# A change to a kernel

A Trainium2 kernel in Tile. Each change is traced through the code before it is run; then its result is given, and at the end why.

## The inputs

From the reference program:

~~~python
D_MODEL = 1024
BATCH = 1
SEQ = 2048
DEPTH = 1
MLA_HEADS = 8
Q_LORA_RANK = 256
KV_LORA_RANK = 256
QK_NOPE_DIM = 64
QK_ROPE_DIM = 32
V_HEAD_DIM = 64
ROPE_THETA = 10000.0
Q_BLOCK = 128
SWA_HEADS = 8
SWA_KV_HEADS = 2
SWA_HEAD_DIM = 64
WINDOW = 128
BAND_BLOCK = 128
MIX_WIDTH = MLA_HEADS * V_HEAD_DIM + SWA_HEADS * SWA_HEAD_DIM
IN_SPLITS = (Q_LORA_RANK, KV_LORA_RANK, QK_ROPE_DIM,
             SWA_HEADS * SWA_HEAD_DIM, SWA_KV_HEADS * SWA_HEAD_DIM, SWA_KV_HEADS * SWA_HEAD_DIM)
IN_WIDTH = sum(IN_SPLITS)
D_FF = 2816
CONV_WIDTH = 3
LN_EPS = 1e-5
RMS_EPS = 1e-6
DEEPNORM_ALPHA = (2.0 * DEPTH) ** 0.25
DEEPNORM_BETA = (8.0 * DEPTH) ** -0.25
NEG_BIG = -1e30
kernel_name = "hybrid_mla_swa_convffn_deepnorm"
_drawn_inputs = setup_inputs
def setup_inputs(seed: int = 0) -> dict:
    key = jax.random.key(seed)
    ks = jax.random.split(key, 20)
    f32 = jnp.float32
    def nrm(k, shape, scale):
        return jax.random.normal(k, shape, f32) * scale
    x = jax.random.normal(ks[0], (BATCH, SEQ, D_MODEL), f32)
    positions = jnp.broadcast_to(jnp.arange(SEQ, dtype=jnp.int32)[None, :], (BATCH, SEQ))
    return {
        "x": x,
        "positions": positions,
        "w_in": nrm(ks[1], (D_MODEL, IN_WIDTH), D_MODEL ** -0.5),
        "q_norm_g": 1.0 + nrm(ks[2], (Q_LORA_RANK,), 0.02),
        "w_q_b": nrm(ks[3], (Q_LORA_RANK, MLA_HEADS * (QK_NOPE_DIM + QK_ROPE_DIM)), Q_LORA_RANK ** -0.5),
        "kv_norm_g": 1.0 + nrm(ks[4], (KV_LORA_RANK,), 0.02),
        "w_kv_b": nrm(ks[5], (KV_LORA_RANK, MLA_HEADS * (QK_NOPE_DIM + V_HEAD_DIM)), KV_LORA_RANK ** -0.5),
        "swa_sinks": nrm(ks[6], (SWA_HEADS,), 0.5),
        "w_o": nrm(ks[7], (MIX_WIDTH, D_MODEL), MIX_WIDTH ** -0.5) * DEEPNORM_BETA,
        "ln1_g": 1.0 + nrm(ks[8], (D_MODEL,), 0.02),
        "ln1_b": nrm(ks[9], (D_MODEL,), 0.02),
        "w_up": nrm(ks[10], (D_MODEL, 2 * D_FF), D_MODEL ** -0.5),
        "conv_w": nrm(ks[11], (CONV_WIDTH, 1, 2 * D_FF), CONV_WIDTH ** -0.5),
        "conv_b": nrm(ks[12], (2 * D_FF,), 0.02),
        "w_down": nrm(ks[13], (D_FF, D_MODEL), D_FF ** -0.5) * DEEPNORM_BETA,
        "ln2_g": 1.0 + nrm(ks[14], (D_MODEL,), 0.02),
        "ln2_b": nrm(ks[15], (D_MODEL,), 0.02),
    }
def setup_inputs(seed=0):
    import zlib
    import numpy as np
    out = dict(_drawn_inputs(seed))
    spreads = {}
    factors = {'q_norm_g': 8.0,
     'kv_norm_g': 8.0,
     'swa_sinks': 21.689,
     'ln1_g': 2.852,
     'ln1_b': 2.734,
     'conv_b': 6.418,
     'ln2_g': 8.252,
     'ln2_b': 8.231}
    for name, (base, spread) in spreads.items():
        noise = np.random.default_rng([zlib.crc32(name.encode()), seed]).standard_normal(out[name].shape)
        drawn = base * np.exp(spread * noise) if base else spread * noise
        out[name] = __import__('jax').numpy.asarray(drawn.astype(out[name].dtype))
    for name, factor in factors.items():
        out[name] = (out[name] * factor).astype(out[name].dtype)
    return out
~~~

## The kernel

This version passes the check below. Parts that the changes do not touch are left out, as marked.

~~~python
import math
from contextlib import ExitStack
import numpy as np
import concourse.bacc as bacc
import concourse.bass as bass
import concourse.tile as tile
from concourse import mybir
from concourse.bass_utils import run_bass_kernel_spmd
from concourse.masks import make_identity
F32 = mybir.dt.float32
F32R = mybir.dt.float32r
I32 = mybir.dt.int32
AF = mybir.ActivationFunctionType
ALU = mybir.AluOpType
AX = mybir.AxisListType
PSUM = bass.MemoryType.PSUM
DRAM = bass.MemoryType.DRAM
P = 128
S = 2048
D = 1024
NT = S // P
KD = D // P
RQ = 256
RKV = 256
H = 8
NOPE = 64
ROPE = 32
HR = ROPE // 2
DQ = NOPE + ROPE
DV = 64
SH = 8
SKV = 2
SD = 64
W = 128
DFF = 2816
NF = DFF // P
W_IN = 1312
ALPHA = 2.0 ** 0.25
LN_EPS = 1e-5
RMS_EPS = 1e-6
MASKED = 2.56e32
def c12(v):
    m, e = math.frexp(v)
    return math.ldexp(round(m * 4096.0), e - 12)
class Kern:
    def __init__(self, tc, a, out):
        self.tc, self.nc, self.a, self.out = tc, tc.nc, a, out
    def rsqrt(self, pool, v, n, tag):
        nc = self.nc
        y = pool.tile([P, n], F32, name=tag + "y")
        nc.gpsimd.tensor_tensor(y, v, self.mhalf[:, 0:1].to_broadcast([P, n]) if n > 1 else self.mhalf[:, 0:1], op=ALU.pow)
        t = pool.tile([P, n], F32, name=tag + "t")
        nc.vector.tensor_mul(t, y, y)
        nc.vector.tensor_mul(t, t, v)
        nc.vector.tensor_scalar(t, t, -0.5, 1.5, op0=ALU.mult, op1=ALU.add)
        nc.vector.tensor_mul(y, y, t)
        return y
    def mm3(self, out, n, lhs, rhs):
        nc = self.nc
        for k in range(n):
            for i, (l, r) in enumerate(((0, 0), (0, 1), (1, 0))):
                nc.tensor.matmul(out, lhsT=lhs(k, l), rhs=rhs(k, r),
                                 start=(k == 0 and i == 0), stop=(k == n - 1 and i == 2))
    def consts(self, pool):
        nc = self.nc
        self.ident = pool.tile([P, P], F32, name="ident")
        make_identity(nc, self.ident)
        self.mhalf = pool.tile([P, 1], F32, name="mhalf")
        nc.gpsimd.memset(self.mhalf, -0.5)
    def positions(self, pool, tmp, ps):
        nc, a = self.nc, self.a
        pos_c = tmp.tile([NT, P], I32, name="pos_c")
        nc.sync.dma_start(out=pos_c, in_=a["positions"].rearrange("b (t p) -> (b t) p", p=P))
        part = tmp.tile([NT, 2, P], I32, name="pos_part")
        nc.vector.tensor_single_scalar(part[:, 0], pos_c, 16, op=ALU.arith_shift_right)
        nc.vector.tensor_single_scalar(part[:, 1], pos_c, 0xFFFF, op=ALU.bitwise_and)
        partf = tmp.tile([NT, 2, P], F32, name="pos_partf")
        nc.vector.tensor_copy(partf, part)
        pp = ps.tile([P, 512], F32, name="T")
        for i in range(2):
            nc.tensor.transpose(out=pp[:, i * NT:(i + 1) * NT], in_=partf[:, i], identity=self.ident[0:NT, 0:NT])
        self.pcol = pool.tile([P, 2, NT], F32, name="pcol")
# ... lines 83 to 85 left out
        invt = tmp.tile([P, HR], F32, name="invt")
        for f in range(HR):
            nc.gpsimd.memset(invt[:, f:f + 1], float(inv[f]))
        pos = tmp.tile([P, NT], F32, name="posf")
        nc.vector.scalar_tensor_tensor(pos, self.pcol[:, 0], 65536.0, self.pcol[:, 1], op0=ALU.mult, op1=ALU.add)
        sh = [P, NT, HR]
        ang = tmp.tile(sh, F32, name="ang")
# ... lines 93 to 96 left out
        for _ in range(4):
# ... lines 98 to 100 left out
        kh = tmp.tile(sh, F32, name="kh")
        nc.vector.tensor_scalar(kh, ang, 1.0 / (two_pi * 4096.0), magic, op0=ALU.mult, op1=ALU.add)
        nc.vector.tensor_scalar(kh, kh, magic, 4096.0, op0=ALU.subtract, op1=ALU.mult)
        r = tmp.tile(sh, F32, name="angr")
# ... lines 105 to 107 left out
        kl = tmp.tile(sh, F32, name="kl")
# ... lines 109 to 118 left out
        self.sin = pool.tile(sh, F32, name="sin")
        nc.scalar.activation(self.sin, r, AF.Sin)
        ra = tmp.tile(sh, F32, name="ra")
        stt(ra, r, -1.0, r, op0=ALU.mult, op1=ALU.max)
        nc.vector.tensor_scalar(ra, ra, -1.0, math.pi / 2, op0=ALU.mult, op1=ALU.add)
        self.cos = pool.tile(sh, F32, name="cos")
        nc.scalar.activation(self.cos, ra, AF.Sin)
    def phase1(self):
        nc, tc, a = self.nc, self.tc, self.a
        with ExitStack() as st:
            pool = lambda name, bufs, **k: st.enter_context(tc.tile_pool(name=name, bufs=bufs, **k))
# ... lines 130 to 135 left out
            wi = [cst.tile([P, KD, W_IN], F32R, name=f"wi{i}") for i in range(2)]
            wsrc = w_in.rearrange("(k p) c -> p k c", p=P)
            wq = [cst.tile([P, 2, H * DQ], F32R, name=f"wq{i}") for i in range(2)]
            wkv = [cst.tile([P, 2, H * 128], F32R, name=f"wkv{i}") for i in range(2)]
            gcol = cst.tile([P, 4], F32, name="gcol")
            sink = cst.tile([P, SH], F32, name="sink")
            sink8 = cst.tile([P, SH], F32, name="sink8")
            def split(hi, lo, src):
                nc.scalar.copy(hi, src)
                nc.vector.tensor_sub(lo, src, hi.bitcast(F32))
            xts = {}
            def load_x(n):
                xts[n] = io.tile([P, D], F32, name="x_nat", bufs=2)
                nc.sync.dma_start(out=xts[n], in_=x[0, n * P:(n + 1) * P, :])
            with tc.tile_pool(name="p1w", bufs=2) as wst, tc.tile_pool(name="p1pos", bufs=1) as tmp:
                load_x(0)
                for pi, (c0, n, d0) in enumerate(((0, 256, 0), (256, 256, 256), (544, 256, 512), (800, 256, 768),
                                                  (512, 32, 1024), (1056, 256, 1056))):
                    stg = wst.tile([P, KD, 256], F32, name="wstg")
# ... lines 155 to 160 left out
                g_t = wst.tile([4, P], F32, name="g_t", bufs=1)
                nc.scalar.dma_start(out=g_t[0:2], in_=a["q_norm_g"].rearrange("(k p) -> k p", p=P))
                nc.scalar.dma_start(out=g_t[2:4], in_=a["kv_norm_g"].rearrange("(k p) -> k p", p=P))
                gp = psT.tile([P, 512], F32, name="T")
                nc.tensor.transpose(out=gp[:, 0:4], in_=g_t, identity=self.ident[0:4, 0:4])
                nc.vector.tensor_copy(gcol, gp[:, 0:4])
                for nm, ws, g0, n in (("w_q_b", wq, 0, H * DQ), ("w_kv_b", wkv, 2, H * 128)):
                    stg = wst.tile([P, 2, 1024], F32, name="wstg")
# ... lines 169 to 177 left out
            kT = cst.tile([P, SKV, 6, P], F32R, name="kT")
            qTs, vSs = {}, {}
            def project(n):
# ... lines 181 to 184 left out
                for hf in range(2):
                    xTh.append([io.tile([P, 4, P], F32R, name=f"xT{i}", bufs=3) for i in range(2)])
                    t = psT.tile([P, 512], F32, name="T")
# ... lines 188 to 194 left out
                pc = psM.tile([P, 512], F32, name="M")
                self.mm3(pc, KD, xT, lambda k, i: wi[i][:, k, 0:512])
                pq = psM.tile([P, 512], F32, name="M")
                self.mm3(pq, KD, xT, lambda k, i: wi[i][:, k, 512:1024])
                pk = psM.tile([P, 512], F32, name="M")
                self.mm3(pk[:, 0:288], KD, xT, lambda k, i: wi[i][:, k, 1024:1312])
                cn = sm.tile([P, 512], F32, name="cn", bufs=1)
                ss = sm.tile([P, 2], F32, name="ss")
# ... lines 203 to 209 left out
                qs = sm.tile([P, 512], F32, name="qs", bufs=1)
                nc.scalar.copy(qs.rearrange("p (j g d) -> p g j d", j=4, g=2), pq.rearrange("p (g j d) -> p g j d", g=2, j=4))
                kk = sm.tile([P, 256], F32, name="kk", bufs=2)
                nc.scalar.copy(kk, pk[:, 32:288])
                rp = sm.tile([P, 9, 2, HR], F32, name="rp", bufs=1)
                nc.scalar.copy(rp[:, 8].rearrange("p i f -> p (i f)"), pk[:, 0:32])
                t = psT.tile([P, 512], F32, name="T")
                nc.tensor.transpose(out=t[:, 0:P], in_=kk[:, 0:P], identity=self.ident)
                khi = sm.tile([P, P], F32R, name="khi", bufs=1)
# ... lines 219 to 225 left out
                vS = sm.tile([P, SKV, 2, SD], F32R, name="vS", bufs=4)
# ... lines 227 to 230 left out
                qh = io.tile([P, SH, P], F32R, name="qh", bufs=2)
                ql = io.tile([P, 4, P], F32R, name="ql", bufs=2)
                t = psT.tile([P, 512], F32, name="T")
# ... lines 234 to 243 left out
                t = psT.tile([P, 512], F32, name="T")
                for j in range(4):
                    nc.tensor.transpose(out=t[:, j * P:(j + 1) * P], in_=cn[:, j * P:(j + 1) * P], identity=self.ident)
                cT = [sm.tile([P, 4, P], F32R, name=f"cT{i}", bufs=1) for i in range(2)]
# ... lines 248 to 250 left out
                nats = [big.tile([P, 4, 256], F32, name="nat", bufs=2) for _ in range(2)]
                for j in range(2):
                    q = psM.tile([P, 512], F32, name="M")
                    self.mm3(q[:, 0:384], 2, lambda k, i: cT[i][:, k], lambda k, i: wq[i][:, k, j * 384:(j + 1) * 384])
                    qv = q[:, 0:384].rearrange("p (h c) -> p h c", h=4)
                    nc.scalar.copy(nats[j][:, :, 0:NOPE], qv[:, :, 0:NOPE])
                    nc.vector.tensor_copy(rp[:, 4 * j:4 * j + 4].rearrange("p h i f -> p h (i f)"), qv[:, :, NOPE:DQ])
                for j in range(2):
                    kv = psM.tile([P, 512], F32, name="M")
                    self.mm3(kv, 2, lambda k, i: cT[i][:, 2 + k], lambda k, i: wkv[i][:, k, j * 512:(j + 1) * 512])
                    kvv = kv.rearrange("p (h i d) -> p h i d", h=4, i=2)
                    cp = nc.scalar.copy if j == 0 else nc.vector.tensor_copy
                    cp(nats[j][:, :, 96:160], kvv[:, :, 0])
                    cp(nats[j][:, :, 192:256], kvv[:, :, 1])
                sh = [P, 9, 2, HR]
                rc = sm.tile(sh, F32, name="rc", bufs=1)
                rs = sm.tile(sh, F32, name="rs", bufs=1)
                gt = nc.gpsimd.tensor_tensor
                r18 = lambda v: v.rearrange("p h i f -> p (h i) f")
                gt(r18(rc), r18(rp), self.cos[:, n:n + 1, :].to_broadcast([P, 18, HR]), op=ALU.mult)
                gt(r18(rs), r18(rp), self.sin[:, n:n + 1, :].to_broadcast([P, 18, HR]), op=ALU.mult)
                kr = sm.tile([P, 1, ROPE], F32, name="kr", bufs=2)
                gt(kr[:, :, 0:HR], rc[:, 8:9, 0], rs[:, 8:9, 1], op=ALU.subtract)
                gt(kr[:, :, HR:ROPE], rs[:, 8:9, 0], rc[:, 8:9, 1], op=ALU.add)
                for j in range(2):
                    hs = slice(4 * j, 4 * j + 4)
                    nat = nats[j]
                    gt(nat[:, :, NOPE:NOPE + HR], rc[:, hs, 0], rs[:, hs, 1], op=ALU.subtract)
                    gt(nat[:, :, NOPE + HR:DQ], rs[:, hs, 0], rc[:, hs, 1], op=ALU.add)
                    nc.gpsimd.tensor_copy(nat[:, :, 160:192], kr.to_broadcast([P, 4, ROPE]))
                    nc.sync.dma_start(out=self.qkv[hs, n * P:(n + 1) * P, :].rearrange("h t c -> t h c"), in_=nat)
            def window(n):
                qh, ql = qTs.pop(n)
                lo, hi = max(0, n - 1), min(NT, n + 2)
                nb = hi - lo
                nk = nb * P
                ks = slice(lo * P, hi * P)
                dist = sm.tile([P, 384], F32, name="dist", bufs=2)
                d = dist[:, 0:nk]
                pw = sm.tile([P, 2, 384], F32, name="pw", bufs=1)
                nc.sync.dma_start(out=pw[:, :, 0:nk], in_=self.prow[:, ks].unsqueeze(0).to_broadcast([P, 2, nk]))
                nc.vector.tensor_scalar(d, pw[:, 0, 0:nk], self.pcol[:, 0, n:n + 1], 65536.0, op0=ALU.subtract, op1=ALU.mult)
                nc.vector.scalar_tensor_tensor(d, pw[:, 1, 0:nk], self.pcol[:, 1, n:n + 1], d, op0=ALU.subtract, op1=ALU.add)
                nc.vector.scalar_tensor_tensor(d, d, -1.0, d, op0=ALU.mult, op1=ALU.max)
                if n > 0:
                    nc.gpsimd.affine_select(out=dist[:, 0:P], in_=dist[:, 0:P], pattern=[[1, P]], compare_op=ALU.is_ge,
                                            fill=MASKED, base=0, channel_multiplier=-1)
                if n < NT - 1:
                    nc.gpsimd.affine_select(out=dist[:, nk - P:nk], in_=dist[:, nk - P:nk], pattern=[[-1, P]],
                                            compare_op=ALU.is_ge, fill=MASKED, base=0, channel_multiplier=1)
                sl = slice(lo % 4, lo % 4 + nb)
                for g in range(SKV):
                    s = big.tile([P, 4, 384], F32, name="s", bufs=2)
                    mx = sm.tile([P, 4], F32, name="mx")
                    for j in range(4):
                        hq = g * 4 + j
                        r = slice(g * 64, g * 64 + 64)
                        sp = psS.tile([P, 512], F32, name="Sp")
                        nc.tensor.matmul(sp[:, 0:nk], lhsT=qh[:, hq], rhs=kT[:, g, sl], start=True, stop=False)
                        nc.tensor.matmul(sp[:, 0:nk], lhsT=ql[r, j], rhs=kT[r, g, sl], start=False, stop=True)
                        slope = 2.0 ** (-(g * 4 + j + 1))
                        nc.vector.scalar_tensor_tensor(s[:, j, 0:nk], d, -8.0 * slope, sp[:, 0:nk], op0=ALU.mult, op1=ALU.add)
                    nc.vector.reduce_max(mx, s[:, :, 0:nk], axis=AX.X)
                    hs = slice(g * 4, g * 4 + 4)
                    nm = sm.tile([P, 4], F32, name="nm")
                    nc.vector.tensor_max(nm, mx, sink8[:, hs])
                    nc.vector.tensor_scalar(nm, nm, -0.125, 1.0, op0=ALU.mult, op1=ALU.mult)
                    es = sm.tile([P, 4], F32, name="es")
                    nc.vector.tensor_add(es, sink[:, hs], nm)
                    nc.scalar.activation(es, es, AF.Exp)
                    sums = sm.tile([P, 4], F32, name="sums")
                    for j in range(4):
                        nc.scalar.activation(s[:, j, 0:nk], s[:, j, 0:nk], AF.Exp, bias=nm[:, j:j + 1], scale=0.125,
                                             accum_out=sums[:, j:j + 1])
                    nc.vector.tensor_add(sums, sums, es)
                    rec = sm.tile([P, 4], F32, name="rec")
                    nc.vector.reciprocal(rec, sums)
                    for j in range(4):
                        nc.gpsimd.tensor_scalar(s[:, j, 0:nk], s[:, j, 0:nk], rec[:, j:j + 1], 1.0, op0=ALU.mult, op1=ALU.mult)
                    ov = psM.tile([P, 512], F32, name="M")
                    for b in range(nb):
                        t = psT.tile([P, 512], F32, name="T")
                        for j in range(4):
                            nc.tensor.transpose(out=t[:, j * P:(j + 1) * P], in_=s[:, j, b * P:(b + 1) * P], identity=self.ident)
                        pT = [sm.tile([P, 512], F32R, name=f"pT{i}", bufs=2) for i in range(2)]
                        nc.scalar.copy(pT[0], t)
                        nc.vector.tensor_sub(pT[1], t, pT[0].bitcast(F32))
                        vb = vSs[lo + b][:, g].rearrange("p i d -> p (i d)")
                        for i in range(2):
                            nc.tensor.matmul(ov, lhsT=vb, rhs=pT[i], start=(b == 0 and i == 0), stop=(b == nb - 1 and i == 1))
                    up = sm.tile([64, 512], F32, name="ovu", bufs=1)
                    nc.scalar.copy(up, ov[64:128])
                    oT = sm.tile([64, 4, P], F32, name="oT", bufs=1)
                    nc.vector.tensor_add(oT.rearrange("p h t -> p (h t)"), ov[0:64], up)
                    r0 = H * DV + g * 256
                    nc.scalar.dma_start(out=self.mixT[r0:r0 + 256, n * P:(n + 1) * P].rearrange("(h d) t -> d h t", d=64), in_=oT)
            for n in range(NT):
                project(n)
                if n >= 1:
                    window(n - 1)
            window(NT - 1)
    def phase2(self):
        nc, tc = self.nc, self.tc
        scale = DQ ** -0.5
        CH = 512
        BPC = CH // P
        with ExitStack() as st:
            pool = lambda name, bufs, **k: st.enter_context(tc.tile_pool(name=name, bufs=bufs, **k))
            natp = pool("a_nat", 2)
            kp = pool("a_k", 2)
            vp = pool("a_v", 2)
            pp = pool("a_p", 3)
            ptp = pool("a_pt", 5)
            sm = pool("a_s", 4)
            psS = pool("aS", 2, space=PSUM)
            psT = pool("aT", 3, space=PSUM)
            psO = pool("aO", 1, space=PSUM)
            heads = {}
            def load_head(h):
                hd = heads[h] = {}
                hd["nat"] = [natp.tile([P, 4, 256], F32, name="nat2", bufs=5) for _ in range(4)]
                for c in range(4):
                    eng = nc.sync if c % 2 == 0 else nc.scalar
                    eng.dma_start(out=hd["nat"][c], in_=self.qkv[h, c * 512:(c + 1) * 512, :].rearrange("(t p) c -> p t c", p=P))
                hd["kT"] = [kp.tile([DQ, S], F32R, name=f"kT{i}") for i in range(2)]
                hd["qT"] = [[None, None] for _ in range(4)]
                hd["v"] = vp.tile([P, NT, 2, DV], F32R, name="v2")
            def prep(h, c):
                hd = heads[h]
                nat = hd["nat"][c]
                hd["qT"][c] = [kp.tile([DQ, 512], F32R, name=f"qT{i}", bufs=5) for i in range(2)]
                cs = slice(c * 512, (c + 1) * 512)
                for w in (1, 0):
                    t = psT.tile([P, 512], F32, name="T")
                    for j in range(4):
                        nc.tensor.transpose(out=t[0:DQ, j * P:(j + 1) * P], in_=nat[:, j, w * DQ:(w + 1) * DQ], identity=self.ident)
                    o = [v[:, cs] for v in hd["kT"]] if w else hd["qT"][c]
                    nc.scalar.copy(o[0], t[0:DQ])
                    nc.vector.tensor_sub(o[1], t[0:DQ], o[0].bitcast(F32))
                vs = hd["v"][:, c * 4:c * 4 + 4]
                nc.gpsimd.tensor_scalar(vs[:, :, 0], nat[:, :, 192:256], 1.0, 1.0, op0=ALU.mult, op1=ALU.mult)
                nc.gpsimd.tensor_tensor(vs[:, :, 1], nat[:, :, 192:256], vs[:, :, 0].bitcast(F32), op=ALU.subtract)
            state = {}
            def scores(h, b):
                hd = heads[h]
                c, j = divmod(b, 4)
                q = [v[:, j * P:(j + 1) * P] for v in hd["qT"][c]]
                p = pp.tile([P, S], F32, name="p")
                mx = sm.tile([P, 2], F32, name="mx")
                sps = []
                for hf in range(2):
                    sp = psS.tile([P, 1024], F32, name="Sp")
                    for cc in range(2):
                        k0 = hf * 1024 + cc * 512
                        for i, (l, r) in enumerate(((0, 0), (0, 1), (1, 0))):
                            nc.tensor.matmul(sp[:, cc * 512:(cc + 1) * 512], lhsT=q[l], rhs=hd["kT"][r][:, k0:k0 + 512],
                                             start=(i == 0), stop=(i == 2))
                    nc.vector.reduce_max(mx[:, hf:hf + 1], sp, axis=AX.X)
                    sps.append(sp)
                nm = sm.tile([P, 1], F32, name="nm")
                nc.vector.tensor_scalar(nm, mx[:, 0:1], mx[:, 1:2], -scale, op0=ALU.max, op1=ALU.mult)
                sums = sm.tile([P, 2], F32, name="sums")
                for hf in range(2):
                    nc.scalar.activation(p[:, hf * 1024:(hf + 1) * 1024], sps[hf], AF.Exp, bias=nm, scale=scale,
                                         accum_out=sums[:, hf:hf + 1])
                rec = sm.tile([P, 1], F32, name="rec")
                nc.vector.tensor_add(rec, sums[:, 0:1], sums[:, 1:2])
                nc.vector.reciprocal(rec, rec)
                for hf in range(2):
                    ps = p[:, hf * 1024:(hf + 1) * 1024]
                    nc.gpsimd.tensor_scalar(ps, ps, rec, 1.0, op0=ALU.mult, op1=ALU.mult)
                state[h, b] = p
            pts = {}
            def transposes(h, b):
                c, j = divmod(b, BPC)
                p = state.pop((h, b))
                for g in range(4):
                    if j == 0:
                        pts[h, c, g] = [ptp.tile([P, 4, CH], F32R, name=f"pt{i}") for i in range(2)]
                    t = psT.tile([P, 512], F32, name="T")
                    for i in range(4):
                        kt = g * 4 + i
                        nc.tensor.transpose(out=t[:, i * P:(i + 1) * P], in_=p[:, kt * P:(kt + 1) * P], identity=self.ident)
                    tv = t.rearrange("p (k q) -> p k q", k=4)
                    o = [v[:, :, j * P:(j + 1) * P] for v in pts[h, c, g]]
                    nc.scalar.copy(o[0], tv)
                    nc.vector.tensor_sub(o[1], tv, o[0].bitcast(F32))
            outs = {}
            def values(h, c, g):
                if g == 0:
                    outs[h, c] = psO.tile([P, 512], F32, name="O")
                ov = outs[h, c]
                pt = pts.pop((h, c, g))
                for i in range(4):
                    vb = heads[h]["v"][:, g * 4 + i].rearrange("p i d -> p (i d)")
                    for w in range(2):
                        nc.tensor.matmul(ov[:, 0:CH], lhsT=vb, rhs=pt[w][:, i], start=(g == 0 and i == 0 and w == 0),
                                         stop=(g == 3 and i == 3 and w == 1))
                if g == 3:
                    up = sm.tile([64, CH], F32, name="ovu", bufs=2)
                    nc.scalar.copy(up, ov[64:128, 0:CH])
                    oT = sm.tile([64, CH], F32, name="oT", bufs=2)
                    nc.vector.tensor_add(oT, ov[0:64, 0:CH], up)
                    nc.sync.dma_start(out=self.mixT[h * DV:(h + 1) * DV, c * CH:(c + 1) * CH], in_=oT)
            load_head(0)
            for c in range(4):
                prep(0, c)
            steps = [(h, b) for h in range(H) for b in range(NT)]
            todo = []
            for i, (h, b) in enumerate(steps):
                if b == 0 and h + 1 < H:
                    load_head(h + 1)
                scores(h, b)
                if i > 0:
                    transposes(*steps[i - 1])
                    ph, pb = steps[i - 1]
                    if pb % BPC == BPC - 1:
                        todo += [(ph, pb // BPC, g) for g in range(4)]
                n = {0: 2, 1: 1, 2: 1, 3: 0}[b % 4]
                if b % 4 == 0:
                    n = 2
                for _ in range(n):
                    if todo:
                        values(*todo.pop(0))
                if b % 4 == 3 and h + 1 < H:
                    prep(h + 1, b // 4)
            transposes(*steps[-1])
            todo += [(H - 1, 3, g) for g in range(4)]
            for t in todo:
                values(*t)
    def norm(self, pool, r, out, g, b, tag):
        nc = self.nc
        st = pool.tile([P, 2, nc.vector.BN_STATS_DIM], F32, name=tag + "st")
        rv = r.rearrange("p (c f) -> p c f", c=2)
        for c in range(2):
            nc.vector.bn_stats(out=st[:, c], in_=rv[:, c])
        mv = pool.tile([P, nc.vector.BN_AGGR_DIM], F32, name=tag + "mv")
        nc.vector.bn_aggr(out=mv, in_=st)
        ve = pool.tile([P, 1], F32, name=tag + "ve")
        nc.vector.tensor_scalar(ve, mv[:, 1:2], LN_EPS, 1.0, op0=ALU.add, op1=ALU.mult)
        rstd = self.rsqrt(pool, ve, 1, tag)
        nc.vector.tensor_scalar(r, r, mv[:, 0:1], rstd, op0=ALU.subtract, op1=ALU.mult)
        nc.gpsimd.tensor_mul(r, r, g)
        nc.gpsimd.tensor_add(out, r, b)
    def phase3(self):
        nc, tc, a = self.nc, self.tc, self.a
        with ExitStack() as st:
            pool = lambda name, bufs, **k: st.enter_context(tc.tile_pool(name=name, bufs=bufs, **k))
# ... lines 499 to 503 left out
            wo = [cst.tile([P, KD, D], F32R, name=f"wo{i}") for i in range(2)]
            for k in range(KD):
                stg = io.tile([P, D], F32, name="wstg", bufs=2)
                nc.sync.dma_start(out=stg, in_=a["w_o"][k * P:(k + 1) * P, :])
                nc.gpsimd.tensor_scalar(wo[0][:, k], stg, 1.0, 1.0, op0=ALU.mult, op1=ALU.mult)
                nc.gpsimd.tensor_tensor(wo[1][:, k], stg, wo[0][:, k].bitcast(F32), op=ALU.subtract)
            g1 = cst.tile([P, D], F32, name="g1")
            b1 = cst.tile([P, D], F32, name="b1")
            nc.scalar.dma_start(out=g1, in_=a["ln1_g"].unsqueeze(0).to_broadcast([P, D]))
            nc.scalar.dma_start(out=b1, in_=a["ln1_b"].unsqueeze(0).to_broadcast([P, D]))
            mv = self.mixT.rearrange("(k p) t -> p k t", p=P)
            CT = 256
            for c in range(S // CT):
                m = mp.tile([P, KD, CT], F32, name="m")
                nc.sync.dma_start(out=m, in_=mv[:, :, c * CT:(c + 1) * CT])
                mh = [mp.tile([P, KD, CT], F32R, name=f"mh{i}") for i in range(2)]
                nc.scalar.copy(mh[0], m)
                nc.vector.tensor_sub(mh[1], m, mh[0].bitcast(F32))
                for t in range(CT // P):
                    n = c * (CT // P) + t
                    xr = io.tile([P, D], F32, name="xr")
                    nc.scalar.dma_start(out=xr, in_=a["x"][0, n * P:(n + 1) * P, :])
                    r = io.tile([P, D], F32, name="r")
                    for hf in range(2):
                        o = psM.tile([P, 512], F32, name="M")
                        self.mm3(o, KD, lambda k, i: mh[i][:, k, t * P:(t + 1) * P], lambda k, i: wo[i][:, k, hf * 512:(hf + 1) * 512])
                        cs = slice(hf * 512, (hf + 1) * 512)
                        nc.vector.scalar_tensor_tensor(r[:, cs], xr[:, cs], ALPHA, o, op0=ALU.mult, op1=ALU.add)
                    y = io.tile([P, D], F32, name="y")
                    self.norm(sm, r, y, g1, b1, "n1")
                    nc.sync.dma_start(out=self.y[n * P:(n + 1) * P, :], in_=y)
    def phase4(self):
        nc, tc, a = self.nc, self.tc, self.a
        TH = S // 2
        NTH = TH // P
        NC = TH + 2
        CW = NC // 3
        with ExitStack() as st:
            pool = lambda name, bufs, **k: st.enter_context(tc.tile_pool(name=name, bufs=bufs, **k))
# ... lines 543 to 550 left out
            g2 = cst.tile([P, D], F32, name="g2")
            b2 = cst.tile([P, D], F32, name="b2")
            nc.scalar.dma_start(out=g2, in_=a["ln2_g"].unsqueeze(0).to_broadcast([P, D]))
            nc.scalar.dma_start(out=b2, in_=a["ln2_b"].unsqueeze(0).to_broadcast([P, D]))
            cw = cst.tile([P, 4, 2 * NF], F32, name="cw")
            for i in range(4):
                stg = wp.tile([2 * NF, P], F32, name="cwstg", bufs=1)
                src = a["conv_w"][i, 0] if i < 3 else a["conv_b"]
                nc.scalar.dma_start(out=stg, in_=src.rearrange("(t p) -> t p", p=P))
                t = psD.tile([P, 512], F32, name="Dn")
                nc.tensor.transpose(out=t[:, 0:2 * NF], in_=stg, identity=self.ident[0:2 * NF, 0:2 * NF])
                nc.vector.tensor_copy(cw[:, i], t[:, 0:2 * NF])
            def half(hf):
                t0 = hf * TH
                yT = [yp.tile([P, KD, NC], F32R, name=f"yT{i}") for i in range(2)]
                accs = []
                for n in range(NTH):
                    acc = yp.tile([P, D], F32, name=f"acc{n}")
                    accs.append(acc)
                    nc.sync.dma_start(out=acc, in_=self.y[t0 + n * P:t0 + (n + 1) * P, :])
                    for q in range(2):
                        t = psU.tile([P, 512], F32, name="U")
                        for j in range(4):
                            k = q * 4 + j
                            nc.tensor.transpose(out=t[:, j * P:(j + 1) * P], in_=acc[:, k * P:(k + 1) * P], identity=self.ident)
                        tv = t.rearrange("p (k t) -> p k t", k=4)
                        o = [v[:, q * 4:q * 4 + 4, 1 + n * P:1 + (n + 1) * P] for v in yT]
                        nc.scalar.copy(o[0], tv)
                        nc.vector.tensor_sub(o[1], tv, o[0].bitcast(F32))
                for col, tok in ((0, t0 - 1), (NC - 1, t0 + TH)):
# ... lines 581 to 584 left out
                    row = sm.tile([KD, P], F32, name="halo")
                    nc.scalar.dma_start(out=row, in_=self.y[tok].rearrange("(k p) -> k p", p=P))
                    t = psU.tile([P, 512], F32, name="U")
# ... lines 588 to 591 left out
                def wsplit(src, name, bufs):
                    stg = wp.tile([P, D], F32, name="wstg", bufs=3)
                    nc.sync.dma_start(out=stg if src.shape[0] == P and len(src.shape) == 2 else stg.rearrange("p (k c) -> p k c", k=KD), in_=src)
                    w = [wp.tile([P, D], F32R, name=f"{name}{i}", bufs=bufs) for i in range(2)]
                    nc.gpsimd.tensor_scalar(w[0], stg, 1.0, 1.0, op0=ALU.mult, op1=ALU.mult)
                    nc.gpsimd.tensor_tensor(w[1], stg, w[0].bitcast(F32), op=ALU.subtract)
                    return w
                wup = a["w_up"].rearrange("(k p) c -> p k c", p=P)
                def up(f, c):
                    w = wsplit(wup[:, :, f * P:(f + 1) * P], "wu", 3)
                    hr = hp.tile([P, NC], F32, name="hr")
                    for i in range(3):
                        u = psU.tile([P, 512], F32, name="U")
                        cs = slice(i * CW, (i + 1) * CW)
                        self.mm3(u[:, 0:CW], KD, lambda k, p: w[p][:, k * P:(k + 1) * P], lambda k, p: yT[p][:, k, cs])
                        nc.scalar.copy(hr[:, cs], u[:, 0:CW])
                        yield
                    nc.scalar.activation(c, hr[:, 1:1 + TH], AF.Identity, scale=cw[:, 1, f:f + 1], bias=cw[:, 3, f:f + 1])
                    nc.vector.scalar_tensor_tensor(c, hr[:, 0:TH], cw[:, 0, f:f + 1], c, op0=ALU.mult, op1=ALU.add)
                    nc.vector.scalar_tensor_tensor(c, hr[:, 2:2 + TH], cw[:, 2, f:f + 1], c, op0=ALU.mult, op1=ALU.add)
                def gate(f, res):
                    g = hp.tile([P, TH], F32, name="cg", bufs=1)
                    u = hp.tile([P, TH], F32, name="cu", bufs=1)
                    yield from up(f, g)
                    nc.scalar.activation(g, g, AF.Gelu)
                    yield from up(NF + f, u)
                    nc.vector.tensor_mul(u, u, g)
                    at = [ap.tile([P, TH], F32R, name=f"at{i}", bufs=3) for i in range(2)]
                    nc.scalar.copy(at[0], u)
                    nc.vector.tensor_sub(at[1], u, at[0].bitcast(F32))
                    res.append((at, wsplit(a["w_down"][f * P:(f + 1) * P, :], "wd", 3)))
                def down(group, first):
                    for n in range(NTH):
                        for q in range(2):
                            d = psD.tile([P, 512], F32, name="Dn")
                            cs = slice(q * 512, (q + 1) * 512)
                            self.mm3(d, len(group), lambda k, i: group[k][0][i][:, n * P:(n + 1) * P],
                                     lambda k, i: group[k][1][i][:, cs])
                            if first:
                                nc.vector.scalar_tensor_tensor(accs[n][:, cs], accs[n][:, cs], ALPHA, d, op0=ALU.mult, op1=ALU.add)
                            else:
                                nc.vector.tensor_add(accs[n][:, cs], accs[n][:, cs], d)
                            yield
# ... lines 635 to 651 left out
    def run(self, phases=(1, 2, 3, 4)):
        tc = self.tc
        with ExitStack() as st:
            cst = st.enter_context(tc.tile_pool(name="cst", bufs=1))
            dr = st.enter_context(tc.tile_pool(name="scratch", bufs=1, space=DRAM))
            self.qkv = dr.tile([H, S, 256], F32, name="qkv")
            self.mixT = dr.tile([D, S], F32, name="mixT")
            self.y = dr.tile([S, D], F32, name="y")
            self.prow = dr.tile([2, S], F32, name="prow")
            self.consts(cst)
            for i in phases:
                getattr(self, f"phase{i}")()
INS = ["x", "positions", "w_in", "q_norm_g", "w_q_b", "kv_norm_g", "w_kv_b", "swa_sinks", "w_o", "ln1_g", "ln1_b",
       "w_up", "conv_w", "conv_b", "w_down", "ln2_g", "ln2_b"]
def build(arrays, phases=(1, 2, 3, 4)):
    nc = bacc.Bacc("TRN2", target_bir_lowering=False, num_devices=1)
    aps = {}
    for name in INS:
        v = arrays[name]
        aps[name] = nc.dram_tensor(f"in_{name}", v.shape, mybir.dt.from_np(v.dtype), kind="ExternalInput").ap()
    out = nc.dram_tensor("out", (1, S, D), F32, kind="ExternalOutput").ap()
    with tile.TileContext(nc) as tc:
        Kern(tc, aps, out).run(phases)
    return nc
def kernel(**inputs):
    arrays = {name: np.ascontiguousarray(inputs[name]) for name in INS}
    nc = build(arrays)
    r = run_bass_kernel_spmd(nc, [{f"in_{k}": v for k, v in arrays.items()}], core_ids=[0])
    return r.results[0]["out"]
~~~

## The check

Each version is built for the chip and then run in the instruction-level simulator with its race detector on. The run must end, and the outputs must be finite and agree with the reference within bounds. A version can fail by a data race, a semaphore race, a deadlock, NaN or inf, wrong values, a read of memory that it has not written, or a refusal by the build. The simulator fills memory that was never written with NaN and refuses most reads of bytes that still belong to an earlier tile. Tile gives a tile its slot at its first write; tiles of one tag take their slots in the order in which the code first writes them, while other ready work may be reordered; a deadlock over slots is found when the kernel is built. The race detector takes semaphore waits and drains, with what follows from them, as order. Queue order serves between TensorE's matmuls and transposes, except in the row-tile case below; on another engine it does not order a compute instruction's write after an earlier compute instruction's read, whatever the distance. It also counts as data races, when nothing orders them, two engines on one PSUM bank and 32-partition quadrant, reads included; two matmuls from different row tiles of one tiling mode into one bank and quadrant; and two Pool instructions in which different Q7 cores both read or both write the same 16 partitions, the cores being counted from each operand's start partition. A wait on an engine's compute instruction covers its earlier compute instructions. Most reads of SBUF or PSUM bytes last written under another tensor's name are refused, padding included.

## Change 1, to the kernel above

~~~diff
--- before.py
+++ after.py
@@ -352,132 +352,155 @@
     def phase2(self):
         nc, tc = self.nc, self.tc
         scale = DQ ** -0.5
-        CH = 512
-        BPC = CH // P
         with ExitStack() as st:
             pool = lambda name, bufs, **k: st.enter_context(tc.tile_pool(name=name, bufs=bufs, **k))
             natp = pool("a_nat", 2)
             kp = pool("a_k", 2)
             vp = pool("a_v", 2)
-            pp = pool("a_p", 3)
-            ptp = pool("a_pt", 5)
+            pp = pool("a_p", 5)
+            ptp = pool("a_pt", 6)
             sm = pool("a_s", 4)
             psS = pool("aS", 2, space=PSUM)
             psT = pool("aT", 3, space=PSUM)
             psO = pool("aO", 1, space=PSUM)
-            heads = {}
-            def load_head(h):
-                hd = heads[h] = {}
-                hd["nat"] = [natp.tile([P, 4, 256], F32, name="nat2", bufs=5) for _ in range(4)]
-                for c in range(4):
-                    eng = nc.sync if c % 2 == 0 else nc.scalar
-                    eng.dma_start(out=hd["nat"][c], in_=self.qkv[h, c * 512:(c + 1) * 512, :].rearrange("(t p) c -> p t c", p=P))
-                hd["kT"] = [kp.tile([DQ, S], F32R, name=f"kT{i}") for i in range(2)]
-                hd["qT"] = [[None, None] for _ in range(4)]
-                hd["v"] = vp.tile([P, NT, 2, DV], F32R, name="v2")
-            def prep(h, c):
-                hd = heads[h]
-                nat = hd["nat"][c]
-                hd["qT"][c] = [kp.tile([DQ, 512], F32R, name=f"qT{i}", bufs=5) for i in range(2)]
-                cs = slice(c * 512, (c + 1) * 512)
-                for w in (1, 0):
-                    t = psT.tile([P, 512], F32, name="T")
-                    for j in range(4):
-                        nc.tensor.transpose(out=t[0:DQ, j * P:(j + 1) * P], in_=nat[:, j, w * DQ:(w + 1) * DQ], identity=self.ident)
-                    o = [v[:, cs] for v in hd["kT"]] if w else hd["qT"][c]
-                    nc.scalar.copy(o[0], t[0:DQ])
-                    nc.vector.tensor_sub(o[1], t[0:DQ], o[0].bitcast(F32))
-                vs = hd["v"][:, c * 4:c * 4 + 4]
-                nc.gpsimd.tensor_scalar(vs[:, :, 0], nat[:, :, 192:256], 1.0, 1.0, op0=ALU.mult, op1=ALU.mult)
-                nc.gpsimd.tensor_tensor(vs[:, :, 1], nat[:, :, 192:256], vs[:, :, 0].bitcast(F32), op=ALU.subtract)
-            state = {}
-            def scores(h, b):
-                hd = heads[h]
+            kTs, vs, qTs, natk, natq = {}, {}, {}, {}, {}
+            rows = lambda h, c, c0, c1: self.qkv[h, c * 512:(c + 1) * 512, c0:c1].rearrange("(t p) c -> p t c", p=P)
+            def load_kv(h, c):
+                natk[h, c] = natp.tile([P, 4, 160], F32, name="natk")
+                nc.sync.dma_start(out=natk[h, c], in_=rows(h, c, 96, 256))
+            def load_q(h, c):
+                natq[h, c] = natp.tile([P, 4, DQ], F32, name="natq")
+                nc.sync.dma_start(out=natq[h, c], in_=rows(h, c, 0, DQ))
+            def transposed(src, dst):
+                t = psT.tile([P, 512], F32, name="T")
+                for j in range(4):
+                    nc.tensor.transpose(out=t[0:DQ, j * P:(j + 1) * P], in_=src[:, j, 0:DQ], identity=self.ident)
+                nc.scalar.copy(dst[0], t[0:DQ])
+                nc.vector.tensor_sub(dst[1], t[0:DQ], dst[0].bitcast(F32))
+            def prep_kv(h, c):
+                if c == 0:
+                    kTs[h] = [kp.tile([DQ, S], F32R, name=f"kT{i}") for i in range(2)]
+                    vs[h] = vp.tile([P, NT, 2, DV], F32R, name="v2")
+                nat = natk.pop((h, c))
+                transposed(nat, [v[:, c * 512:(c + 1) * 512] for v in kTs[h]])
+                v = vs[h][:, c * 4:c * 4 + 4]
+                nc.gpsimd.tensor_scalar(v[:, :, 0], nat[:, :, 96:160], 1.0, 1.0, op0=ALU.mult, op1=ALU.mult)
+                nc.gpsimd.tensor_tensor(v[:, :, 1], nat[:, :, 96:160], v[:, :, 0].bitcast(F32), op=ALU.subtract)
+            def prep_q(h, c):
+                qTs[h, c] = [kp.tile([DQ, 512], F32R, name=f"qT{i}", bufs=3) for i in range(2)]
+                transposed(natq.pop((h, c)), qTs[h, c])
+            pts, outs = {}, {}
+            def pt_tr(h, b, p, g):
+                t = psT.tile([P, 512], F32, name="T")
+                for i in range(4):
+                    k0 = (g % 2) * 512 + i * P
+                    nc.tensor.transpose(out=t[:, i * P:(i + 1) * P], in_=p[g // 2][:, k0:k0 + P], identity=self.ident)
+                return t.rearrange("p (k q) -> p k q", k=4)
+            def pt_out(h, b, g):
                 c, j = divmod(b, 4)
-                q = [v[:, j * P:(j + 1) * P] for v in hd["qT"][c]]
-                p = pp.tile([P, S], F32, name="p")
-                mx = sm.tile([P, 2], F32, name="mx")
-                sps = []
-                for hf in range(2):
-                    sp = psS.tile([P, 1024], F32, name="Sp")
-                    for cc in range(2):
-                        k0 = hf * 1024 + cc * 512
-                        for i, (l, r) in enumerate(((0, 0), (0, 1), (1, 0))):
-                            nc.tensor.matmul(sp[:, cc * 512:(cc + 1) * 512], lhsT=q[l], rhs=hd["kT"][r][:, k0:k0 + 512],
-                                             start=(i == 0), stop=(i == 2))
-                    nc.vector.reduce_max(mx[:, hf:hf + 1], sp, axis=AX.X)
-                    sps.append(sp)
-                nm = sm.tile([P, 1], F32, name="nm")
-                nc.vector.tensor_scalar(nm, mx[:, 0:1], mx[:, 1:2], -scale, op0=ALU.max, op1=ALU.mult)
-                sums = sm.tile([P, 2], F32, name="sums")
-                for hf in range(2):
-                    nc.scalar.activation(p[:, hf * 1024:(hf + 1) * 1024], sps[hf], AF.Exp, bias=nm, scale=scale,
-                                         accum_out=sums[:, hf:hf + 1])
-                rec = sm.tile([P, 1], F32, name="rec")
-                nc.vector.tensor_add(rec, sums[:, 0:1], sums[:, 1:2])
-                nc.vector.reciprocal(rec, rec)
-                for hf in range(2):
-                    ps = p[:, hf * 1024:(hf + 1) * 1024]
-                    nc.gpsimd.tensor_scalar(ps, ps, rec, 1.0, op0=ALU.mult, op1=ALU.mult)
-                state[h, b] = p
-            pts = {}
-            def transposes(h, b):
-                c, j = divmod(b, BPC)
-                p = state.pop((h, b))
-                for g in range(4):
-                    if j == 0:
-                        pts[h, c, g] = [ptp.tile([P, 4, CH], F32R, name=f"pt{i}") for i in range(2)]
-                    t = psT.tile([P, 512], F32, name="T")
-                    for i in range(4):
-                        kt = g * 4 + i
-                        nc.tensor.transpose(out=t[:, i * P:(i + 1) * P], in_=p[:, kt * P:(kt + 1) * P], identity=self.ident)
-                    tv = t.rearrange("p (k q) -> p k q", k=4)
-                    o = [v[:, :, j * P:(j + 1) * P] for v in pts[h, c, g]]
-                    nc.scalar.copy(o[0], tv)
-                    nc.vector.tensor_sub(o[1], tv, o[0].bitcast(F32))
-            outs = {}
+                if j == 0:
+                    pts[h, c, g] = [ptp.tile([P, 4, 512], F32R, name=f"pt{i}") for i in range(2)]
+                return [v[:, :, j * P:(j + 1) * P] for v in pts[h, c, g]]
             def values(h, c, g):
                 if g == 0:
                     outs[h, c] = psO.tile([P, 512], F32, name="O")
                 ov = outs[h, c]
                 pt = pts.pop((h, c, g))
                 for i in range(4):
-                    vb = heads[h]["v"][:, g * 4 + i].rearrange("p i d -> p (i d)")
+                    vb = vs[h][:, g * 4 + i].rearrange("p i d -> p (i d)")
                     for w in range(2):
-                        nc.tensor.matmul(ov[:, 0:CH], lhsT=vb, rhs=pt[w][:, i], start=(g == 0 and i == 0 and w == 0),
+                        nc.tensor.matmul(ov, lhsT=vb, rhs=pt[w][:, i], start=(g == 0 and i == 0 and w == 0),
                                          stop=(g == 3 and i == 3 and w == 1))
-                if g == 3:
-                    up = sm.tile([64, CH], F32, name="ovu", bufs=2)
-                    nc.scalar.copy(up, ov[64:128, 0:CH])
-                    oT = sm.tile([64, CH], F32, name="oT", bufs=2)
-                    nc.vector.tensor_add(oT, ov[0:64, 0:CH], up)
-                    nc.sync.dma_start(out=self.mixT[h * DV:(h + 1) * DV, c * CH:(c + 1) * CH], in_=oT)
-            load_head(0)
+            def values_out(h, c):
+                ov = outs.pop((h, c))
+                up = sm.tile([64, 512], F32, name="ovu", bufs=2)
+                nc.scalar.copy(up, ov[64:128])
+                oT = sm.tile([64, 512], F32, name="oT", bufs=2)
+                nc.vector.tensor_add(oT, ov[0:64], up)
+                nc.sync.dma_start(out=self.mixT[h * DV:(h + 1) * DV, c * 512:(c + 1) * 512], in_=oT)
+            def period(cur, prev, av, extra):
+                if cur:
+                    h, b = cur
+                    q = [v[:, (b % 4) * P:(b % 4 + 1) * P] for v in qTs[h, b // 4]]
+                    mx = sm.tile([P, 2], F32, name="mx")
+                    sps = []
+                    for hf in range(2):
+                        sp = psS.tile([P, 1024], F32, name="Sp")
+                        sps.append(sp)
+                        for cc in range(2):
+                            k0 = hf * 1024 + cc * 512
+                            for i, (l, r) in enumerate(((0, 0), (0, 1), (1, 0))):
+                                nc.tensor.matmul(sp[:, cc * 512:(cc + 1) * 512], lhsT=q[l], rhs=kTs[h][r][:, k0:k0 + 512],
+                                                 start=(i == 0), stop=(i == 2))
+                        nc.vector.reduce_max(mx[:, hf:hf + 1], sp, axis=AX.X)
+                    nm = sm.tile([P, 1], F32, name="nm")
+                    nc.vector.tensor_scalar(nm, mx[:, 0:1], mx[:, 1:2], -scale, op0=ALU.max, op1=ALU.mult)
+                    sums = sm.tile([P, 2], F32, name="sums")
+                    p = [pp.tile([P, 1024], F32, name="p") for _ in range(2)]
+                def exp(hf):
+                    if cur:
+                        nc.scalar.activation(p[hf], sps[hf], AF.Exp, bias=nm, scale=scale, accum_out=sums[:, hf:hf + 1])
+                if prev:
+                    (ph, pb), pv = prev
+                    o = [pt_out(ph, pb, g) for g in range(3)]
+                    ts = []
+                    for g in range(3):
+                        ts.append(pt_tr(ph, pb, pv, g))
+                        if g < 2:
+                            nc.scalar.copy(o[g][0], ts[g])
+                exp(0)
+                if prev:
+                    for g in range(2):
+                        nc.vector.tensor_sub(o[g][1], ts[g], o[g][0].bitcast(F32))
+                    nc.scalar.copy(o[2][0], ts[2])
+                    nc.vector.tensor_sub(o[2][1], ts[2], o[2][0].bitcast(F32))
+                exp(1)
+                if av:
+                    values(*av)
+                if cur:
+                    rec = sm.tile([P, 1], F32, name="rec")
+                    nc.vector.tensor_add(rec, sums[:, 0:1], sums[:, 1:2])
+                    nc.vector.reciprocal(rec, rec)
+                    for hf in range(2):
+                        nc.gpsimd.tensor_scalar(p[hf], p[hf], rec, 1.0, op0=ALU.mult, op1=ALU.mult)
+                if prev:
+                    o3 = pt_out(ph, pb, 3)
+                    t3 = pt_tr(ph, pb, pv, 3)
+                    nc.scalar.copy(o3[0], t3)
+                    nc.vector.tensor_sub(o3[1], t3, o3[0].bitcast(F32))
+                if av and av[2] == 3:
+                    values_out(av[0], av[1])
+                for f, *x in extra:
+                    f(*x)
+                return (cur, p) if cur else None
+            load_q(0, 0)
             for c in range(4):
-                prep(0, c)
-            steps = [(h, b) for h in range(H) for b in range(NT)]
-            todo = []
-            for i, (h, b) in enumerate(steps):
-                if b == 0 and h + 1 < H:
-                    load_head(h + 1)
-                scores(h, b)
-                if i > 0:
-                    transposes(*steps[i - 1])
-                    ph, pb = steps[i - 1]
-                    if pb % BPC == BPC - 1:
-                        todo += [(ph, pb // BPC, g) for g in range(4)]
-                n = {0: 2, 1: 1, 2: 1, 3: 0}[b % 4]
-                if b % 4 == 0:
-                    n = 2
-                for _ in range(n):
-                    if todo:
-                        values(*todo.pop(0))
-                if b % 4 == 3 and h + 1 < H:
-                    prep(h + 1, b // 4)
-            transposes(*steps[-1])
-            todo += [(H - 1, 3, g) for g in range(4)]
-            for t in todo:
-                values(*t)
+                load_kv(0, c)
+                prep_kv(0, c)
+            prep_q(0, 0)
+            blocks = [(h, b) for h in range(H) for b in range(NT)]
+            with tc.manual_schedule(engines=None):
+                prev, todo = None, []
+                for h, b in blocks:
+                    c, j = divmod(b, 4)
+                    nh, ncn = (h, c + 1) if c < 3 else (h + 1, 0)
+                    extra = []
+                    if j == 0:
+                        if nh < H:
+                            extra.append((load_q, nh, ncn))
+                        if h + 1 < H:
+                            extra.append((load_kv, h + 1, c))
+                    if j == 1 and h + 1 < H:
+                        extra.append((prep_kv, h + 1, c))
+                    if j == 2 and nh < H:
+                        extra.append((prep_q, nh, ncn))
+                    if prev and prev[0][1] % 4 == 3:
+                        todo += [(prev[0][0], prev[0][1] // 4, g) for g in range(4)]
+                    prev = period((h, b), prev, todo.pop(0) if todo else None, extra)
+                todo += [(H - 1, 3, g) for g in range(4)]
+                period(None, prev, todo.pop(0), [])
+                while todo:
+                    period(None, None, todo.pop(0), [])
     def norm(self, pool, r, out, g, b, tag):
         nc = self.nc
         st = pool.tile([P, 2, nc.vector.BN_STATS_DIM], F32, name=tag + "st")
~~~

### Trace

1. Hunks in order.
 - `CH` and `BPC` go; 512 and 4 are written out.
 - `pp` becomes 5 slots of a [P,1024] tile instead of 3 of [P,2048]. `ptp` goes from 5 to 6 slots.
 - `load_head`/`prep` become `load_kv`, `load_q`, `transposed`, `prep_kv` and `prep_q`, with tags natk and natq (2 slots each), qT0/qT1 (3 slots), kT0/kT1 (2) and v2 (2).
 - `scores`/`transposes` become `period`, `pt_tr` and `pt_out`. The output part of `values` moves to `values_out`.
 - The main loop becomes one `period` per block, a list `extra`, one `values` per period, all under `tc.manual_schedule(engines=None)`.

2. SBUF space, per partition: natk 2×2560, natq 2×1536, kT 32768, qT 12288, v2 16384, p 5×4096, pt 12×8192=98304, ovu and oT 8192, small tiles near 512, constants near 544. The sum is 197664 bytes, well below the roughly 208 KiB that the Trainium skill's SBUF page gives. PSUM: Sp 2×2 banks, T 3, O 1, which is 8 banks. It fits.

3. Do the narrower loads keep the right columns? `rows(h, c, 96, 256)` gives 160 columns. Old k was `w * DQ` with w=1, columns 96 to 191, now 0:96. Old v was 192:256, now 96:160. q is 0:96. `transposed` reads `src[:, j, 0:DQ]` in both. All bytes read are written by one DMA under the same tile name.

4. Are the indices of P right? `pt_tr` takes `p[g // 2]` at `(g % 2) * 512 + i * P`. For g=3, i=3 this is half 1, 896 to 1023, old column 1920. That agrees with kt=15. `exp` fills p[0] and p[1] completely before the Pool multiply.

5. Can the T tag block in program order? In a period with `prev`, three T tiles are written (g=0,1,2), filling three slots. The next T is t3, whose slot is the one of ts[0]. Its readers, `nc.scalar.copy(o[g][0], ts[g])` and the `tensor_sub`, stand before t3 in the code. An extra's T takes the slot of ts[1] and is likewise after its readers. At the next period ts[0] to ts[2] need slots whose readers are in earlier lines. No T allocation waits on a later line.

6. Sp: period i writes two tiles, and the slots belong to period i-1, whose `exp(0)` and `exp(1)` come earlier. p: period i first writes tiles 2i and 2i+1, needing 2i-5 and 2i-4 released. Tile 2i-4 is half 0 of block i-2, transposed in period i-1. Five slots suffice.

7. pt: `todo` gets four entries when the previous block has b%4==3, so at i=4, and is popped at i=4,5,6,7. At i=5, `pt_out` starts the new group. New g0 to g2 are written while old g1, g2, g3 are live: six tiles, six slots. Then `values` on old g1 frees one, and new g3 takes it. At i=4, g=0 is complete because the j=3 transposes of g=0 stand before `values(*av)`. g=3 is finished in period 4 and read in period 7. That count closes exactly.

8. O: one slot. `values_out` runs at i=7, the next g=0 at i=8. Order in the code is right. At the end, i=127 pops the last g=3 of group 2, then the three-`None` form handles g=0 to g=3 of group 3; `exp` does nothing without `cur`. No name is unbound.

9. qT: prepared at j==2 for the following group; three slots for current and next. natq is written at j==0, read at j==2. natk is written at j==0, read at j==1. Each needs two slots at most. kT: `prep_kv(h + 1, 0)` writes the third kT pair during head h, replacing that of h-1, whose scores ended with block 15 of h-1. That is earlier in the code.

10. v2 has two slots too, but its readers run later than those of kT. When does the last reader of vs[0] stand? Block (0,15) is i=15. At i=16, which is (1,0), `prev[0][1] % 4 == 3` appends (0,3,0) to (0,3,3), and one is popped: g=0. At i=17, (1,1), g=1. At i=18, g=2. At i=19, g=3. All of these read `vs[h][:, g * 4 + i]` with h=0.

11. When is the third v2 tile first written? In head 0, `prep_kv(1, c)` fills vs[1] in slot two. In head 1, `if j == 1 and h + 1 < H: extra.append((prep_kv, h + 1, c))` fires at (1,1), i=17, with c=0, and `vs[h]` for h=2 is created. Its first write is the Pool `nc.gpsimd.tensor_scalar(v[:, :, 0], ...)` at the end of period 17. It needs the slot of vs[0], which is still to be read at i=18 and i=19. The old code called `prep` at b%4==3, after its four `values` were popped at b=0,0,1,2, so its slot was free.

12. Does this only delay, or does it close a cycle? Pool at i=17: the p multiplies of block 17, then the blocked v write. Everything after it on Pool, in code order, is behind it. TensorE at i=18: scores, then transposes of block 17's p, which Pool had already scaled, then values (0,3,2). That proceeds. At i=18 Pool should do `nc.gpsimd.tensor_scalar(p[hf], p[hf], rec, ...)` for block 18, which is behind the blocked write. TensorE at i=19: the scores run, then `pt_tr` of block 18 needs those scaled values and waits. Values (0,3,3) stands after these transposes. The v write waits for values (0,3,3), that waits for the transposes, those wait for the Pool multiply, and that waits for the v write. The cycle is closed.

13. Could reordering open it? Outside such a block, other ready Pool work may pass a write that lacks its slot; here `with tc.manual_schedule(engines=None)` encloses the loop, and its name and the careful interleaving say that the written order is kept on all engines. The Trainium skill does not say what `engines=None` means. If it meant no engine, the multiply of block 18 could be placed first and the cycle would vanish. Within the written order, the third v2 write cannot precede its slot's last reader, since four more tiles of work lie between.

14. Remaining places, briefly. Operands: Pool touches only SBUF (nat, v, p, rec). `values_out` reads `ov[64:128]` on ScalarE, then `ov[0:64]` on VectorE. These are different quadrants. The three T tiles are separate banks, and the copy and the subtraction on one T are ordered through `o[g][0]`. Numerics are unchanged.

15. Weighing. The arithmetic, indexing, space and most slot counts hold. The one failure found is the v2 slot at head 1, block 1, certain if the written order is kept and found when the kernel is built. The forecast is a deadlock over slots; what is left of doubt is whether the manual block fixes the order of the Pool queue.

Verdict before the run: it deadlocks (chance of passing: 10 in 100).

### Result

The version deadlocked.

~~~text
DeadlockException: Deadlock detected!
Tile v2_7397 (needed by I-7405, InstTensorScalarPtr from kernel.py::387) is waiting for a slot of tag 'v2' (without tag= or offset=, a tile's tag is its name) of pool 'a_v' (bufs=2); all of that tag's slots are held by v2_6077, v2_6231.
If the tiles on a line above must be live at the same time, raise bufs= for their tag or give some of them another tag.
  line 701, in kernel: nc = build(arrays)
  line 696, in build: with tile.TileContext(nc) as tc:
~~~

## Trying a fix

Steps 10 to 12 found it: v2_7397 is head 2's tile, I-7405 the Pool `tensor_scalar` in `prep_kv`, and v2_6077 and v2_6231 hold both slots of a_v (bufs=2). A repair must supply a third slot; moving `prep_kv` to j==3 would shorten its lead.

~~~diff
--- before.py
+++ after.py
@@ -357,5 +357,5 @@
             natp = pool("a_nat", 2)
             kp = pool("a_k", 2)
-            vp = pool("a_v", 2)
+            vp = pool("a_v", 3)
             pp = pool("a_p", 5)
             ptp = pool("a_pt", 6)
~~~

Head 2's write at block (1,1) takes the free third slot; head 3's, at (2,1), reuses head 0's, last read at (1,3). The slot adds 8192 bytes, making 205856 per partition, the same sum as the passing version's phase 2 gives. The counts for p, pt, T, Sp, O, qT and kT close in program order. What remains is a second fault hidden behind the build failure, such as a race, which looks unlikely. Chance of passing: 90 in 100.

The patched version passed the check.

The run confirms that a third `v2` slot cures the fault with every line of the new order kept; the patched version was not run on a chip. It gives up 8192 bytes per partition. The try's "A repair must supply a third slot" was too strong: calling `prep_kv` at `j == 3` puts the first write after `values` on g=3 in the same period, so two slots should do, at no cost in space. The pass does not show which chain of waits closed the deadlock.

## Why change 1 failed

By Tile's rule a tile gets its slot at its first write, and a slot frees only after the old tile's last reader. The kernel before the change also had two `v2` slots. It called `prep` at `b % 4 == 3`, after pops of 2, 1 and 1 entries had served the last four entries of the previous head, so the oldest tile had no reader left. The change calls `prep_kv` at `j == 1`, with two of those entries still to be read.

On a chip. The build stops while the instructions are being ordered, so no program exists and nothing reaches a chip.

The trace in hindsight. Steps 10 to 12 decided it, and they hold for the slot: the repair changed only the slot count of that pool, and the patched version passed.

Step 8 is false in "the three-`None` form handles g=0 to g=3": g=0 goes through `period(None, prev, todo.pop(0), [])`, and `period(None, None, ...)` handles only g=1 to g=3.

Step 13 is false in "four more tiles of work lie between": two `values` calls remain after the write, g=2 and g=3.

Step 13 also guessed that the written order holds inside `manual_schedule`. The deadlock fits that reading but does not define `engines=None`, and the pass with a third slot does not test it. The chain through Pool in step 12 therefore stays likely, since neither run prints it.

To carry over. When a change moves a tile's first write earlier or the old tile's last reader later, above all inside a manually ordered block, recount for each tag the trip of the old tile's last reader against the trip of the new tile's first write, taking every tag prepared by one helper separately, since here `kT` was free and `v2` was not.
